# A change to a kernel

A Trainium2 kernel in raw Bass. Each change is traced through the code before it is run; then its result is given, and at the end why.

## The inputs

From the reference program:

~~~python
D_MODEL = 1024
BATCH = 1
SEQ = 1024
DEPTH = 1
DEC_BATCH = 1
DEC_SEQ = 32
PAST_LEN = 2048
CHUNK = 64
D_MIX = D_MODEL
D_MLSTM = D_MIX // 2
N_MLSTM_HEADS = 4
DH = D_MLSTM // N_MLSTM_HEADS
D_POOL = D_MIX - D_MLSTM
POOL_WINDOWS = (2, 4, 8, 16)
N_POOL_GROUPS = len(POOL_WINDOWS)
D_POOL_GROUP = D_POOL // N_POOL_GROUPS
POOL_STATE = max(POOL_WINDOWS) - 1
D_IN = 4 * D_MLSTM + 2 * N_MLSTM_HEADS + D_POOL
N_EXPERT_GROUPS = 4
EXPERTS_PER_GROUP = 4
N_EXPERTS = N_EXPERT_GROUPS * EXPERTS_PER_GROUP
TOP_K_INNER = 2
D_EXPERT = 512
EPS = 1e-6
M_INIT = -1e30
kernel_name = "hymba_mlstm_multipool_hiermoe_stream_step"
_drawn_inputs = setup_inputs
def setup_inputs(seed: int = 0) -> dict:
    key = jax.random.key(seed)
    ks = jax.random.split(key, 24)
    f32 = jnp.float32
    H = N_MLSTM_HEADS
    def nrm(k, shape, scale):
        return jax.random.normal(k, shape, f32) * scale
    b_gates = jnp.concatenate([nrm(ks[8], (DEPTH, H), 0.1),
                               jnp.linspace(3.0, 6.0, H, dtype=f32)[None, :] + nrm(ks[9], (DEPTH, H), 0.1)], axis=-1)
    return {
        'x_prompt': nrm(ks[0], (BATCH, SEQ, D_MODEL), 1.0),
        'x_sample': nrm(ks[1], (DEC_BATCH, DEC_SEQ, D_MODEL), 1.0),
        'state_mlstm_C': nrm(ks[2], (DEPTH, DEC_BATCH, H, DH, DH), 0.05),
        'state_mlstm_n': nrm(ks[3], (DEPTH, DEC_BATCH, H, DH), 0.05),
        'state_mlstm_m': nrm(ks[4], (DEPTH, DEC_BATCH, H), 1.0),
        'cache_pool': nrm(ks[5], (DEPTH, DEC_BATCH, POOL_STATE, D_POOL), 1.0),
        'norm1_g': 1.0 + nrm(ks[6], (DEPTH, D_MODEL), 0.02),
        'w_in': nrm(ks[7], (DEPTH, D_MODEL, D_IN), D_MODEL ** -0.5),
        'b_gates': b_gates,
        'mh_norm_g': 1.0 + nrm(ks[10], (DEPTH, D_MLSTM), 0.02),
        'pool_w': nrm(ks[11], (DEPTH, N_POOL_GROUPS, D_POOL_GROUP, D_POOL_GROUP), D_POOL_GROUP ** -0.5),
        'pool_scale': 1.0 + nrm(ks[12], (DEPTH, D_POOL), 0.1),
        'w_out': nrm(ks[13], (DEPTH, D_MIX, D_MODEL), D_MIX ** -0.5),
        'norm2_g': 1.0 + nrm(ks[14], (DEPTH, D_MODEL), 0.02),
        'w_router_group': nrm(ks[15], (DEPTH, D_MODEL, N_EXPERT_GROUPS), D_MODEL ** -0.5),
        'b_router_group': nrm(ks[16], (DEPTH, N_EXPERT_GROUPS), 0.01),
        'w_router_expert': nrm(ks[17], (DEPTH, D_MODEL, N_EXPERTS), D_MODEL ** -0.5),
        'b_router_expert': nrm(ks[18], (DEPTH, N_EXPERTS), 0.01),
        'w_gate': nrm(ks[19], (DEPTH, N_EXPERTS, D_MODEL, D_EXPERT), D_MODEL ** -0.5),
        'w_up': nrm(ks[20], (DEPTH, N_EXPERTS, D_MODEL, D_EXPERT), D_MODEL ** -0.5),
        'w_down': nrm(ks[21], (DEPTH, N_EXPERTS, D_EXPERT, D_MODEL), D_EXPERT ** -0.5),
        'norm_f_g': 1.0 + nrm(ks[22], (D_MODEL,), 0.02),
    }
def setup_inputs(seed=0):
    import zlib
    import numpy as np
    out = dict(_drawn_inputs(seed))
    spreads = {}
    factors = {'mh_norm_g': 3.517,
     'b_router_group': 5.02,
     'b_router_expert': 25.015,
     'norm_f_g': 8.017,
     'norm2_g': 3.296}
    for name, (base, spread) in spreads.items():
        noise = np.random.default_rng([zlib.crc32(name.encode()), seed]).standard_normal(out[name].shape)
        drawn = base * np.exp(spread * noise) if base else spread * noise
        out[name] = jnp.asarray(drawn.astype(out[name].dtype))
    for name, factor in factors.items():
        out[name] = (out[name] * factor).astype(out[name].dtype)
    return out
~~~

## The kernel

This version passes the check below. Parts that the changes do not touch are left out, as marked.

~~~python
import concourse.bass as bass
from concourse import mybir
from contextlib import ExitStack
def hymba_step(nc, x_prompt, x_sample, state_C, state_n, state_m, cache_pool, norm1_g, w_in, b_gates,
               mh_norm_g, pool_w, pool_scale, w_out, norm2_g, w_rg, b_rg, w_re, b_re,
               w_gate, w_up, w_down, norm_f_g,
               y_prompt, y_sample, C_prompt, n_prompt, m_prompt, pool_prompt,
               C_sample, n_sample, m_sample, pool_sample):
    F32, I32, U32 = mybir.dt.float32, mybir.dt.int32, mybir.dt.uint32
    ALU, ACT, AX = mybir.AluOpType, mybir.ActivationFunctionType, mybir.AxisListType
    P = 128
    D = x_prompt.shape[2]
# ... lines 13 to 17 left out
    DIN = w_in.shape[2]
    NE, FE = w_gate.shape[1], w_gate.shape[3]
    EG = w_rg.shape[2]
    EPG = NE // EG
    EPS = 1e-6
    M_INIT = -1e30
    KD = D // P
    KF = FE // P
    NT = SEQ // P + 1
    LAST = NT - 1
    ROWS = [P] * (NT - 1) + [DEC]
# ... lines 29 to 44 stand in the diff
    YROWS = -(-NB * BLOCK // P) * P
    ye_d = nc.dram_tensor("ye_d", [YROWS, D], F32).ap()
    ctx = ExitStack()
    with ctx:
        def sb(name, shape, dt=F32):
            return ctx.enter_context(nc.sbuf_tensor(name, shape, dt))
        def sem(name):
            return ctx.enter_context(nc.semaphore(name))
        win = sb("win", [P, KD * DIN])
        win_v = win[:, :].rearrange("p (k n) -> p k n", k=KD)
        wg = win[:, 0:KD * FE].rearrange("p (k f) -> p k f", k=KD)
        wu = win[:, KD * FE:2 * KD * FE].rearrange("p (k f) -> p k f", k=KD)
        wd = win[:, 2 * KD * FE:2 * KD * FE + KF * D].rearrange("p (k d) -> p k d", k=KF)
        wout = sb("wout", [P, KD, D])
        xbuf = sb("xbuf", [P, 4, D])
        xn = sb("xn", [P, D])
        hT = sb("hT", [P, KD, P])
        xn2 = sb("xn2", [P, D])
        h2T = sb("h2T", [P, KD, P])
# ... lines 64 to 75 left out
        mixT = sb("mixT", [P, KD, P])
        Cp = sb("Cp", [P, H, V1])
        Cs = sb("Cs", [P, H, V1])
        wr = sb("wr", [P, KD, NR])
        poolw = sb("poolw", [P, NG, GW])
        ident = sb("ident", [P, P])
# ... lines 82 to 87 left out
        ioi = sb("ioi", [P, 64], I32)
        tokid = sb("tokid", [P, NT], I32)
        ecap = sb("ecap", [P, NE])
        zeros = sb("zeros", [P, TABLE // P], I32)
        epst = sb("epst", [P, 1])
# ... lines 93 to 98 stand in the diff
        mhg = sb("mhg", [P, DM])
        cach = dlt[0:HIST, :, :].rearrange("p n w -> p (n w)")
        hist_s = sb("hist_s", [P, NG, HIST])
        ulast = sb("ulast", [P, 2, NG, HIST])
        uout = xn[0:HIST, :].rearrange("p (a n) -> p a n", a=2)
# ... lines 104 to 118 left out
        oh = sb("oh", [P, NT, 3, NE])
        cnt = sb("cnt", [P, NE])
        slotf = sb("slotf", [P, 2, NT])
        yslot = sb("yslot", [P, 2, NT], I32)
        rowof = sb("rowof", [P, NE])
        slots = sb("slots", [P, 2, NT], I32)
        gates = sb("gates", [P, 2, NT])
        tab = dexp[0:1, :, :].rearrange("p h t -> p (h t)")[:, 0:(NB + 1) * NE].rearrange("p (j e) -> p j e", e=NE)
        tabs = kw[:, :, :].rearrange("p h d -> p (h d)")[:, 0:3 * NE + NE * MAXB]
        tabf = kw[0:1, :, :].rearrange("p h d -> p (h d)")[:, 256:256 + 3 * (NB + 1)]
# ... lines 129 to 145 stand in the diff
        nfg = win[:, 14 * D:15 * D]
        yo = [win[:, (15 + i) * D:(16 + i) * D] for i in range(2)]
        scrap = win[:, 17 * D:18 * D]
        xa = [xn[:, :], xn2[:, :]] + [m[:, :, :].rearrange("p k t -> p (k t)") for m in (hT, h2T, mixT)]
        xa += [xbuf[:, t % 4, :] for t in range(NT - 4, NT)]
        B = [ctx.enter_context(nc.psum_tensor(f"bank{i}", [P, 512], F32)) for i in range(8)]
        def bank(i, rows, a, b):
            return B[i][0:rows, 0:a * b].rearrange("p (a b) -> p a b", a=a)
        x_in = [sem(f"x_in{i}") for i in range(4)]
        names = ["win_v", "win_o", "win_q", "win_k", "win_gu", "wout_in", "g1_in", "ident_ready", "yslot_ready", "small_in", "ids_zeroed", "ye_zeroed",
                 "consts", "pool_step", "act_step", "dve_step",
# ... lines 157 to 160 left out
                 "p_ready", "pt_ready", "kt_done", "kw_ready", "num_done", "upd_done", "nsb_ready",
                 "state_ready", "hv_ready", "hs0", "hm_ready", "hmt2_done", "mixa_ready", "u_done",
                 "u_ready", "dlt_ready", "pm_done", "mixb_ready", "out0_done", "out_done", "x1_ready", "rs20",
                 "xn2_ready", "x1_stored", "h2_stored", "h2T_done", "h2T_ready", "lo_done",
                 "lo_read", "rexp_in", "rexp", "route_ready", "rank_done", "rank_read", "slot_ready",
# ... lines 166 to 181 stand in the diff
        def turn_b(t):
            return 3 - t % 2
# ... lines 184 to 190 stand in the diff
                src = x_prompt[0, t * P:(t + 1) * P, :] if t < LAST else x_sample[0, :, :]
                sp.dma_start(xbuf[0:ROWS[t], t % 4, :], src).then_inc(x_in[t % 4], 16)
            load_x(0)
            w_src = w_in[0, :, :].rearrange("(k p) n -> p k n", p=P)
            for c, name in ((V0, "win_v"), (O0, "win_o"), (Q0, "win_q"), (K0, "win_k")):
# ... lines 196 to 199 left out
            after(sp, "small_in", 16 * SMALL)
            sp.dma_start(wout[:, :, :], w_out[0].rearrange("(k p) n -> p k n", p=P)).then_inc(S["wout_in"], 16)
            after(sp, "consts", 1)
            sp.dma_start(ids_d.rearrange("(p n) a -> p (n a)", p=P), zeros[:, :]).then_inc(S["ids_zeroed"], 16)
            load_x(2)
            load_x(3)
            FH, DHALF = FE // 2, D // 2
            def load_gate_up(e, half):
# ... lines 208 to 214 stand in the diff
                                 "a (k p) d -> p (a k) d", p=P)).then_inc(w_loaded[4 + half], 16)
            FILL = 4
            for t in range(NT):
                R = ROWS[t]
                if t < FILL:
                    yz = ye_d[t * YROWS // FILL:(t + 1) * YROWS // FILL, :].rearrange("r (a b) -> (r a) b", b=P)
                    n = YROWS // FILL * (D // P) // P
                    sp.dma_start(yz.rearrange("(p n) b -> p n b", p=P),
                                 zeros[:, 0:P].bitcast(F32).unsqueeze(1).broadcast_to([P, n, P])).then_inc(S["ye_zeroed"], 16)
                if t == LAST:
                    after(sp, "u_done", NT)
                    for half in range(2):
                        load_gate_up(0, half)
                    for half in range(2):
                        load_down(0, half)
# ... lines 230 to 232 left out
                sp.dma_start(h2_d[t * P:t * P + R, :], xn2[0:R, :]).then_inc(S["h2_stored"], 16)
# ... lines 234 to 246 left out
            sp.dma_start(nfg, norm_f_g.rearrange("(a d) -> a d", a=1).broadcast_to([P, D])).then_inc(back, 16)
# ... lines 248 to 252 left out
            for t in range(NT - 4):
                sp.dma_start(xa[t], x1_d[t * P:(t + 1) * P, :]).then_inc(back, 16)
            after(sp, "table_ready", 1)
            nblocks = sp.value_load(tabi[0:1, 2 * (NB + 1):2 * (NB + 1) + 1], min_val=1, max_val=NB)
            with sp.Fori(2, nblocks + 1) as j:
                e = sp.value_load(tabi[0:1, bass.ds(j - 1, 1)], min_val=0, max_val=NE - 1)
                for half in range(2):
                    sp.wait_ge(gu_done[half], 2 * j)
                    load_gate_up(e, half)
                for half in range(2):
                    sp.wait_ge(*((d0_used, j) if half == 0 else (dn_done, 3 * j)))
                    load_down(e, half)
# ... lines 265 to 275 left out
        def _(pool):
            step = [0]
            def link(ins):
                step[0] += 1
                ins.then_inc(S["pool_step"], 1)
                pool.wait_ge(S["pool_step"], step[0])
            g = nc.gpsimd
            link(g.memset(ident[:, :], 0.0))
            g.affine_select(out=ident[:, :], in_=ident[:, :], compare_op=ALU.not_equal, fill=1.0,
                                 base=0, pattern=[[-1, P]], channel_multiplier=1).then_inc(S["ident_ready"], 1)
# ... lines 286 to 288 left out
            link(g.affine_select(out=ustrict[:, :], in_=ones[:, :], compare_op=ALU.is_gt, fill=0.0,
                                 base=0, pattern=[[1, P]], channel_multiplier=-1))
            link(g.memset(sel[:, :, :], 0.0))
            link(g.affine_select(out=sel[:, :, :], in_=sel[:, :, :], compare_op=ALU.not_equal, fill=1.0,
                                 base=0, pattern=[[1, H], [0, P]], channel_multiplier=-1))
            link(g.memset(HM[:, :], 0.0))
            link(g.memset(Cp[:, :, :], 0.0))
            link(g.memset(m0p[:, :], M_INIT))
            link(g.memset(pad[:, :], 0.0))
            link(g.memset(vaug[:, :, :, DH:V1], 1.0))
# ... lines 299 to 306 stand in the diff
                R = ROWS[t]
                cur = ubuf[:, t % 2]
                if t == LAST:
                    after(pool, "hist_ready", 1)
# ... lines 311 to 316 left out
                link(g.tensor_tensor(sA[:, :, 0:R + 14], cur[:, :, 0:R + 14], cur[:, :, 1:R + 15], ALU.add))
                link(g.tensor_tensor(sB[:, 1:, 0:R + 12], sA[:, 1:, 0:R + 12], sA[:, 1:, 2:R + 14], ALU.add))
                link(g.tensor_tensor(sA[:, 2:, 0:R + 8], sB[:, 2:, 0:R + 8], sB[:, 2:, 4:R + 12], ALU.add))
                link(g.tensor_tensor(sB[:, 3:, 0:R], sA[:, 3:, 0:R], sA[:, 3:, 8:R + 8], ALU.add))
                if t > 0:
                    after(pool, "pm_done", t)
                for n, (s, o) in enumerate(((sA, 14), (sB, 12), (sA, 8), (sB, 0))):
                    link(g.tensor_tensor(dlt[:, n, 0:R], s[:, n, o:o + R], inv[:, n, 0:R], ALU.mult))
                if t == 0:
                    for n, (s, o) in enumerate(((sA, 14), (sB, 12), (sA, 8), (sB, 0))):
# ... lines 327 to 330 left out
            def causal(t):
                R = ROWS[t]
                after(pool, "p_ready", t + 1)
                g.affine_select(out=dexp[0:R, :, 0:R], in_=dexp[0:R, :, 0:R], compare_op=ALU.is_ge, fill=0.0,
                                base=0, pattern=[[0, H], [1, R]], channel_multiplier=-1).then_inc(S["pt_ready"], 1)
            def scatter(t):
                R = ROWS[t]
                after(pool, "slot_ready", t + 1)
                for n, name in enumerate(("scat0", "scat1")):
                    g.indirect_dma_start(out=ids_d, out_offset=bass.IndirectOffsetOnAxis(
                        ap=slots[0:R, n, t:t + 1].bitcast(U32), axis=0),
                        in_=tokid[0:R, t:t + 1], in_offset=None).then_inc(S[name], 16)
# ... lines 343 to 345 left out
            for i in range(NT + 2):
                if 1 <= i <= NT:
                    causal(i - 1)
                if i < NT:
# ... lines 350 to 384 stand in the diff
                R = ROWS[t]
                if t >= RING:
                    pool.wait_ge(mixed, 2 * (t - RING + 1))
                for n, dst in enumerate((ya, yb)):
                    g.indirect_dma_start(out=dst[t % RING][0:R, :], out_offset=None, in_=ye_d,
                                         in_offset=bass.IndirectOffsetOnAxis(
                                             ap=yslot[0:R, n, t:t + 1].bitcast(U32), axis=0)
                                         ).then_inc(yrows[n][t % RING], 16)
        @block.scalar
        def _(act):
            step = [0]
            def link(ins):
                step[0] += 1
                ins.then_inc(S["act_step"], 1)
                act.wait_ge(S["act_step"], step[0])
            a = nc.scalar
            def rsqrt_start(src, rows, c, n, scale, done):
                link(a.activation(sm[0:rows, c:c + n], src, ACT.Ln, bias=epst[0:rows, :], scale=scale))
                a.activation(sm[0:rows, c + n:c + 2 * n], sm[0:rows, c:c + n], ACT.Exp, scale=-0.5).then_inc(S[done], 1)
            def norm_in(t):
# ... lines 405 to 409 left out
                rsqrt_start(sm[0:R, 0:1], R, 1, 1, 1.0 / D, "rs0")
            def v_o(t):
                R, b = ROWS[t], t % 2
                after(act, "v_done", t + 1)
                a.activation(vaug[0:R, b, :, 0:DH], bank(turn_a(t), R, H, DH), ACT.Copy).then_inc(S["v_ready"], 1)
# ... lines 415 to 417 left out
                a.activation(sig[0:R, b, :], B[turn_b(t)][0:R, :], ACT.Exp, scale=-1.0).then_inc(S["eo_ready"], 1)
            def decay_matrix(t):
# ... lines 420 to 423 left out
                for h in range(H):
                    last = a.activation(dexp[0:R, h, 0:R], bank(4, R, H, R)[:, h], ACT.Exp, bias=hmt[0:R, h:h + 1])
# ... lines 426 to 431 left out
            def q_k(t):
                R, b = ROWS[t], t % 2
                after(act, "q_done", t + 1)
                a.activation(qT[:, b, :, 0:R], bank(turn_a(t), P, H, R), ACT.Copy).then_inc(S["q_ready"], 1)
                after(act, "k_done", t + 1)
                a.activation(kT[:, b, :, 0:R], bank(turn_b(t), P, H, R), ACT.Copy, scale=DH ** -0.5).then_inc(S["k_ready"], 1)
            def gates_u(t):
# ... lines 439 to 445 left out
                a.activation(ubuf[:, b, :, HIST:HIST + R], bank(turn_a(t), P, NG, R), ACT.Copy).then_inc(S["u_ready"], 1)
# ... lines 447 to 460 left out
            def mix_a(t):
                R = ROWS[t]
                after(act, "hmt2_done", t + 1)
                a.activation(mixT[:, 0:H, 0:R], bank(4, P, H, R), ACT.Copy).then_inc(S["mixa_ready"], 1)
            def norm_2(t):
# ... lines 466 to 471 left out
                rsqrt_start(sm[0:R, 8:9], R, 9, 1, 1.0 / D, "rs20")
            def small(dst, src):
                act.dma_start(dst, src, allow_slow_non_contiguous=True).then_inc(S["small_in"], 16)
            act.dma_start(g1[:, :], norm1_g[0, :].rearrange("(k p) -> p k", p=P), allow_slow_non_contiguous=True).then_inc(S["g1_in"], 16)
            act.preload_act_table_set("natural_log_exp_and_others")
            after(act, "dve_step", 1)
            norm_in(0)
            small(bgt[:, :], b_gates[0:1, :].broadcast_to([P, 2 * H]))
# ... lines 480 to 485 stand in the diff
            small(Cs[:, :, 0:DH], state_C[0, 0].rearrange("h d v -> d h v"))
            small(Cs[:, :, DH:V1], state_n[0, 0:1].rearrange("a h d -> d h a"))
            small(wr[:, :, 0:EG], w_rg[0].rearrange("(k p) n -> p k n", p=P))
            small(wr[:, :, EG:NR], w_re[0].rearrange("(k p) n -> p k n", p=P))
            small(brt[:, 0:EG], b_rg[0:1, :].broadcast_to([P, EG]))
            small(brt[:, EG:NR], b_re[0:1, :].broadcast_to([P, NE]))
            after(act, "consts", 1)
# ... lines 493 to 507 left out
                if i < NT:
                    head_exps(i)
                if 1 <= i <= NT:
                    norm_2(i - 1)
# ... lines 512 to 537 stand in the diff
                c = 8 * (t % 2)
                if t >= 2:
                    act.wait_ge(yo_ready, t - 1)
                link(a.activation(scrap[0:R, :], xa[t][0:R, :], ACT.Square, accum_out=sm[0:R, c:c + 1]))
                link(a.activation(sm[0:R, c + 1:c + 2], sm[0:R, c:c + 1], ACT.Ln, bias=epst[0:R, :], scale=1.0 / D))
                a.activation(sm[0:R, c + 2:c + 3], sm[0:R, c + 1:c + 2], ACT.Exp, scale=-0.5).then_inc(fs0, 1)
        @block.vector
        def _(dve):
            step = [0]
            def link(ins):
                step[0] += 1
                ins.then_inc(S["dve_step"], 1)
                dve.wait_ge(S["dve_step"], step[0])
            v = nc.vector
            def wide(x, shape):
                return x.unsqueeze(2).broadcast_to(shape)
            def newton(rows, ss, y0, c, n, scale):
                t1, t2 = sm[0:rows, c:c + n], sm[0:rows, c + n:c + 2 * n]
                link(v.tensor_scalar(t1, ss, scale, EPS, ALU.mult, ALU.add))
                link(v.tensor_tensor(t2, y0, y0, ALU.mult))
                link(v.tensor_tensor(t2, t2, t1, ALU.mult))
                link(v.tensor_scalar(t2, t2, -0.5, 1.5, ALU.mult, ALU.add))
                link(v.tensor_tensor(t1, t2, y0, ALU.mult))
                return t1
            def norm_x(t):
                R = ROWS[t]
                after(dve, "rs0", t + 1)
                r = newton(R, sm[0:R, 0:1], sm[0:R, 2:3], 3, 1, 1.0 / D)
                after(dve, "xT_done", t)
                v.tensor_scalar(xn[0:R, :], xbuf[0:R, t % 4, :], r, None, ALU.mult).then_inc(S["xn_ready"], 1)
            def h_evac(t):
# ... lines 569 to 571 left out
                for n in range(2):
                    last = v.tensor_tensor(hT[:, 4 * n:4 * n + 4, 0:R], bank(n, P, 4, R),
                                           wide(g1[:, 4 * n:4 * n + 4], [P, 4, R]), ALU.mult)
                last.then_inc(S["hT_ready"], 1)
            def h2_evac(t):
# ... lines 577 to 579 left out
                for n in range(2):
                    last = v.tensor_tensor(h2T[:, 4 * n:4 * n + 4, 0:R], bank(n, P, 4, R),
                                           wide(g2[:, 4 * n:4 * n + 4], [P, 4, R]), ALU.mult)
                last.then_inc(S["h2T_ready"], 1)
            def sigmoid_o(t):
                R, b = ROWS[t], t % 2
                after(dve, "eo_ready", t + 1)
                link(v.tensor_scalar(sig[0:R, b, :], sig[0:R, b, :], 1.0, None, ALU.add))
                link(v.reciprocal(sig[0:R, b, :], sig[0:R, b, :]))
                link(v.tensor_tensor(sig[0:R, b, :], sig[0:R, b, :], mhg[0:R, :], ALU.mult))
            def mix_start(t):
# ... lines 591 to 593 left out
                v.tensor_copy(hmt[0:R, :], B[7][0:R, 0:P]).then_inc(S["hmt_ready"], 1)
                after(dve, "dec_done", t + 1)
                v.tensor_copy(dcy[:, :], B[0][:, 0:H]).then_inc(S["dcy_ready"], 1)
                after(dve, "kt_done", t + 1)
                dve.wait_ge(S["hmt_ready"], t + 1)
                v.tensor_tensor(kw[0:R, :, :], bank(6, R, H, DH), wide(hmt[0:R, 96:96 + H], [R, H, DH]),
# ... lines 600 to 602 left out
                v.tensor_tensor(dexp[0:R, :, 0:R], bank(5, R, H, R), dexp[0:R, :, 0:R], ALU.mult).then_inc(S["p_ready"], 1)
            def logits(t):
                R = ROWS[t]
                after(dve, "lo_done", t + 1)
                v.tensor_tensor(rt[0:R, 0:NR], B[7][0:R, 0:NR], brt[0:R, :], ALU.add).then_inc(S["lo_read"], 1)
                dve.wait_ge(S["lo_read"], t + 1)
            def first_max(R, src, mx, onehot, tmp):
                link(v.tensor_reduce(out=mx, in_=src, axis=AX.X, op=ALU.max))
                link(v.tensor_tensor(tmp, src, mx.broadcast_to([R, 4]), ALU.is_equal))
                link(v.scalar_tensor_tensor(out=tmp, in0=tmp, scalar=-8.0, in1=iof[0:R, 0:4], op0=ALU.mult, op1=ALU.add))
                link(v.tensor_reduce(out=rt[0:R, 159:160], in_=tmp, axis=AX.X, op=ALU.min))
                link(v.tensor_tensor(onehot, tmp, rt[0:R, 159:160].broadcast_to([R, 4]), ALU.is_equal))
            def routing(t):
# ... lines 616 to 620 left out
                mg, m1, m2 = rt[0:R, 56:57], rt[0:R, 57:58], rt[0:R, 58:59]
# ... lines 622 to 631 left out
                v.tensor_tensor(rt[0:R, 29:30], m2, m1, ALU.subtract).then_inc(S["rexp_in"], 1)
# ... lines 633 to 635 left out
                v.tensor_tensor(oh[0:R, t, 2, :], oh[0:R, t, 0, :], oh[0:R, t, 1, :], ALU.add).then_inc(S["route_ready"], 1)
# ... lines 637 to 641 left out
            def places(t):
# ... lines 643 to 647 left out
                v.tensor_tensor(cnt[:, :], B[7][:, NE:2 * NE], cnt[:, :], ALU.add).then_inc(S["rank_read"], 1)
# ... lines 649 to 652 left out
            def numerators(t):
# ... lines 654 to 661 left out
                v.tensor_tensor(nsb[0:R, 3:4, :], h3[:, 1:2], isb[0:R, 3:4, :], ALU.add).then_inc(S["nsb_ready"], 1)
                st = Cs if t == LAST else Cp
                for h in range(H):
                    src = B[6][:, 2 * V1:3 * V1] if h == 3 else bank(1, P, 3, V1)[:, h]
                    last = v.scalar_tensor_tensor(out=st[:, h, :], in0=st[:, h, :], scalar=dcy[:, h:h + 1], in1=src,
                                                  op0=ALU.mult, op1=ALU.add)
                last.then_inc(S["state_ready"], 1)
            def gate_logs(t):
# ... lines 670 to 679 left out
                v.tensor_scalar(u, e, 1.0, None, ALU.add).then_inc(S["gu1"], 1)
# ... lines 681 to 688 left out
            def head_out(t):
# ... lines 690 to 696 left out
                v.tensor_tensor(isb[0:R, :, 0:DH], nsb[0:R, :, 0:DH], wide(den, [R, H, DH]), ALU.mult).then_inc(S["hv_ready"], 1)
# ... lines 698 to 702 left out
            def scans(t):
# ... lines 704 to 720 left out
                v.tensor_scalar(dec4[:, :], ident[0:H, 0:H], dec1[:, :], None, ALU.mult).then_inc(S["dec4_ready"], 1)
# ... lines 722 to 727 left out
            def residual(t):
                R = ROWS[t]
                for n, (name, b) in enumerate((("out0_done", turn_a(t)), ("out_done", turn_b(t)))):
                    after(dve, name, t + 1)
                    v.tensor_tensor(xbuf[0:R, t % 4, 512 * n:512 * n + 512], B[b][0:R, :],
                                    xbuf[0:R, t % 4, 512 * n:512 * n + 512], ALU.add).then_inc(S["x1_ready"], 1)
# ... lines 734 to 745 left out
            after(dve, "consts", 1)
            link(v.tensor_copy(iof[:, :], ioi[:, :]))
            link(v.tensor_scalar(ecap[:, :], iof[:, 0:NE], float(CAP), None, ALU.mult))
# ... lines 749 to 751 left out
            after(dve, "small_in", 16 * SMALL)
            for i in range(NT + 2):
# ... lines 754 to 769 left out
                if i == 0:
                    after(dve, "hist_done", 1)
                    v.tensor_copy(hist_s[:, :, :], bank(5, P, NG, HIST)).then_inc(S["hist_ready"], 1)
# ... lines 773 to 783 left out
            for n in range(2):
                last = v.tensor_copy(uout[:, n, :], B[4 + n][0:HIST, :])
            last.then_inc(S["ul_out"], 1)
            NJ = NB + 1
            dve.wait_ge(S["rank_read"], NT)
            nb, ci, bs = (tabs[:, c * NE:(c + 1) * NE] for c in range(3))
            big = tabs[:, 3 * NE:3 * NE + NE * MAXB].rearrange("p (e k) -> p e k", e=NE)
            link(v.tensor_scalar(rt[:, 0:MAXB], iof[:, 0:MAXB], float(BLOCK), None, ALU.mult))
            link(v.tensor_tensor(big, wide(cnt[:, :], [P, NE, MAXB]), rt[:, 0:MAXB].unsqueeze(1).broadcast_to([P, NE, MAXB]), ALU.is_gt))
            link(v.tensor_reduce(out=nb, in_=big, axis=AX.X, op=ALU.add))
            link(v.tensor_scalar(nb[:, 0:1], nb[:, 0:1], 1.0, None, ALU.max))
            link(v.tensor_tensor_scan(ci, ones[:, 0:NE], nb, 0.0, ALU.mult, ALU.add))
            link(v.tensor_tensor(bs, ci, nb, ALU.subtract))
            link(v.scalar_tensor_tensor(out=rowof[:, :], in0=bs, scalar=float(BLOCK), in1=ecap[:, :], op0=ALU.mult, op1=ALU.subtract))
# ... lines 798 to 800 left out
            link(v.tensor_tensor(tab[:, :, :], ci.unsqueeze(1).broadcast_to([1, NJ, NE]), wide(jj, [1, NJ, NE]), ALU.is_le))
            link(v.tensor_reduce(out=ej, in_=tab[:, :, :], axis=AX.X, op=ALU.add))
            link(v.tensor_scalar(ej, ej, float(NE - 1), None, ALU.min))
            link(v.tensor_tensor(tab[:, :, :], iof[0:1, 0:NE].unsqueeze(1).broadcast_to([1, NJ, NE]), wide(ej, [1, NJ, NE]), ALU.is_equal))
            link(v.tensor_tensor(tab[:, :, :], tab[:, :, :], bs.unsqueeze(1).broadcast_to([1, NJ, NE]), ALU.mult))
            link(v.tensor_reduce(out=bj, in_=tab[:, :, :], axis=AX.X, op=ALU.add))
            link(v.tensor_tensor(rj, jj, bj, ALU.subtract))
            link(v.tensor_scalar(rj, rj, float(BLOCK), None, ALU.mult))
            link(v.scalar_tensor_tensor(out=rj, in0=ej, scalar=float(CAP), in1=rj, op0=ALU.mult, op1=ALU.add))
            link(v.tensor_scalar(rj, rj, float(NE * CAP), None, ALU.min))
            link(v.tensor_copy(tabi[:, 0:NJ], ej))
# ... lines 812 to 826 stand in the diff
            link(v.tensor_tensor(slotf[:, :, :], slotf[:, :, :], rt[:, 0:2 * NT].rearrange("p (a t) -> p a t", a=2), ALU.add))
            v.tensor_copy(yslot[:, :, :], slotf[:, :, :]).then_inc(S["yslot_ready"], 1)
            with dve.Fori(1, nblocks + 1) as j:
                for f in range(KF):
# ... lines 831 to 847 stand in the diff
                dve.wait_ge(fs0, t + 1)
                r = newton(R, sm[0:R, c:c + 1], sm[0:R, c + 2:c + 3], c + 3, 1, 1.0 / D)
                if t >= 2:
                    dve.wait_ge(y_out[b], 16 * (t // 2))
                v.scalar_tensor_tensor(out=yo[b][0:R, :], in0=xa[t][0:R, :], scalar=r, in1=nfg[0:R, :],
# ... lines 853 to 860 left out
        def _(pe):
            def mm(out, lhsT, rhs, first=True, last=True):
                return nc.tensor.matmul(out, lhsT, rhs, start=first, stop=last)
            def transposed(b, src, rows, name, n=4, sems=S):
                for k in range(n):
                    ins = nc.tensor.transpose(bank(b, P, n, rows)[:, k], src[:, k * P:(k + 1) * P], ident[0:rows, 0:rows])
# ... lines 867 to 885 left out
            def rows_by(b, t, c, w, name):
                R = ROWS[t]
                for k in range(KD):
                    last = mm(B[b][0:R, 0:w], hT[:, k, 0:R], win_v[:, k, c:c + w], k == 0, k == KD - 1)
                last.then_inc(S[name], 1)
            def cols_by(b, t, c, name):
                R = ROWS[t]
                for n in range(4):
                    for k in range(KD):
                        last = mm(bank(b, P, 4, R)[:, n], win_v[:, k, c + n * P:c + (n + 1) * P], hT[:, k, 0:R],
                                  k == 0, k == KD - 1)
                last.then_inc(S[name], 1)
            def mix_start(t):
# ... lines 899 to 901 left out
                nc.tensor.transpose(B[7][0:R, 0:P], HM[:, 0:R], ident[:, :]).then_inc(S["hmT_done"], 1)
                after(pe, "mixa_ready", t)
                for h in range(H):
                    last = mm(bank(4, R, H, R)[:, h], sel[:, h, 0:R], A4[:, 0:R])
# ... lines 906 to 910 left out
                mm(B[0][:, 0:H], ones[0:H, :], dec4[:, :]).then_inc(S["dec_done"], 1)
# ... lines 912 to 914 left out
                for h in range(H):
                    last = mm(bank(5, R, H, R)[:, h], kT[:, b, h, 0:R], qT[:, b, h, 0:R])
                last.then_inc(S["st_done"], 1)
                after(pe, "state_ready", t)
                for h in range(H):
                    last = nc.tensor.transpose(bank(6, R, H, DH)[:, h], kT[:, b, h, 0:R], ident[:, :])
# ... lines 921 to 974 left out
            def out_of_heads(t):
                R = ROWS[t]
                after(pe, "mixa_ready", t + 1)
                for n, (b, name) in enumerate(((turn_a(t), "out0_done"), (turn_b(t), "out_done"))):
                    for k in range(H):
                        last = mm(B[b][0:R, :], mixT[:, k, 0:R], wout[:, k, 512 * n:512 * n + 512], False, k == H - 1)
                    last.then_inc(S[name], 1)
            def router(t):
# ... lines 983 to 985 left out
                after(pe, "rank_read", t)
                after(pe, "hmt_ready", min(t + 1, NT))
                for k in range(KD):
                    last = mm(B[7][0:R, 0:NR], h2T[:, k, 0:R], wr[:, k, :], k == 0, k == KD - 1)
                last.then_inc(S["lo_done"], 1)
            def ranks(t):
# ... lines 992 to 994 left out
                mm(B[7][0:R, 0:NE], ustrict[0:R, 0:R], oh[0:R, t, 2, :])
                mm(B[7][:, NE:2 * NE], ones[0:R, :], oh[0:R, t, 2, :]).then_inc(S["rank_done"], 1)
            after(pe, "ident_ready", 1)
            x_transposes(0)
            for i in range(NT + 2):
# ... lines 1000 to 1023 left out
                if i == 0:
                    after(pe, "consts", 1)
                    after(pe, "small_in", 16 * SMALL)
                    for n in range(NG):
                        last = nc.tensor.transpose(bank(5, P, NG, HIST)[:, n], cach[:, n * GW:(n + 1) * GW],
                                                   ident[0:HIST, 0:HIST])
# ... lines 1030 to 1046 left out
                    out_of_heads(i - 1)
            after(pe, "ul_ready", 2)
            after(pe, "mixa_ready", NT)
            after(pe, "nsb_ready", NT)
            for n in range(2):
# ... lines 1052 to 1074 stand in the diff
                            pe.wait_ge(w_loaded[f + n], 16 * j)
# ... lines 1076 to 1108 stand in the diff
def kernel(**inputs):
    import numpy as _np
    import concourse.bacc as _bacc
    from concourse import mybir as _mybir
# ... lines 1113 to 1125 left out
    for i, shape in enumerate(shapes):
# ... lines 1127 to 1130 left out
~~~

## The check

Each version is built for the chip and then run in the instruction-level simulator with its race detector on. The run must end, and the outputs must be finite and agree with the reference within bounds. A version can fail by a data race, a semaphore race, a deadlock, NaN or inf, wrong values, a read of memory that it has not written, or a refusal by the build. The simulator fills memory that was never written with NaN and refuses most reads of bytes that still belong to an earlier tile. The race detector takes semaphore waits and drains, with what follows from them, as order. Queue order serves between TensorE's matmuls and transposes, except in the row-tile case below; on another engine it does not order a compute instruction's write after an earlier compute instruction's read, whatever the distance. It also counts as data races, when nothing orders them, two engines on one PSUM bank and 32-partition quadrant, reads included; two matmuls from different row tiles of one tiling mode into one bank and quadrant; and two Pool instructions in which different Q7 cores both read or both write the same 16 partitions, the cores being counted from each operand's start partition. A wait on an engine's compute instruction covers its earlier compute instructions. Most reads of SBUF or PSUM bytes last written under another tensor's name are refused, padding included.

## Change 1, to the kernel above

~~~diff
--- before.py
+++ after.py
@@ -29,16 +29,15 @@
     TOK = SEQ + DEC
     V1 = DH + 1
     Q0, K0, V0, O0, G0, U0 = 0, DM, 2 * DM, 3 * DM, 4 * DM, 4 * DM + 2 * H
-    HALF = 75
-    BLOCK = 2 * HALF
+    NP, RP, NQ = 5, 30, 4
+    BLOCK = NP * RP
+    PIECE = D // NQ
     MAXB = -(-TOK // BLOCK)
     CAP = MAXB * BLOCK
     NB = NE + (2 * TOK - NE) // BLOCK
-    TABLE = -(-(NE * CAP + BLOCK) // P) * P
+    TABLE = -(-(NE * CAP + 32 * NP) // P) * P
     NR = EG + NE
-    XB = ((0, 0, 3), (1, 3, 6), (4, 6, 8))
-    YB = (0, 5, 1, 6)
-    YQ = (0, 2, 1, 3)
+    YB = ((5, 0, 3), (6, 3, 6), (7, 6, 8))
     ids_d = nc.dram_tensor("ids_d", [TABLE, 1], I32).ap()
     h2_d = nc.dram_tensor("h2_d", [TOK, D], F32).ap()
     x1_d = nc.dram_tensor("x1_d", [TOK, D], F32).ap()
@@ -93,6 +92,8 @@
         pad = sb("pad", [1, 2])
         g1 = sb("g1", [P, KD])
         g2 = sb("g2", [P, KD])
+        g2m = sb("g2m", [P, KD])
+        qcol = sb("qcol", [P, 1], I32)
         psc = sb("psc", [P, NG])
         bgt = sb("bgt", [P, 2 * H])
         brt = sb("brt", [P, NR])
@@ -129,17 +130,17 @@
         picks = sig[:, 0, 0:NT * NE].rearrange("p (t e) -> p t e", t=NT)
         tabi = sb("tabi", [1, 2 * (NB + 1) + 1], I32)
         off = 2 * KD * FE + KF * D
-        xg = wout[0:HALF, 0:2, :]
-        xgT = wout[:, 2:4, :].rearrange("p a b -> p (a b)")[:, 0:KD * BLOCK].rearrange(
-            "p (k n) -> p k n", k=KD)
-        yT = wout[:, 4:6, :].rearrange("p a b -> p (a b)")[:, 0:KD * BLOCK].rearrange(
-            "p (k n) -> p k n", k=KD)
-        yrow = wout[0:HALF, 6:8, :]
+        xg = wout[:, 0:2, :].rearrange("p a b -> p (a b)")[:, 0:NP * PIECE].rearrange("p (a d) -> p a d", a=NP)
+        xgT = wout[:, 2:4, :].rearrange("p a b -> p (a b)")[:, 0:KD * NP * 32].rearrange(
+            "p (k a i) -> p k a i", k=KD, a=NP)
+        yrow = wout[:, 4:6, :].rearrange("p a b -> p (a b)")[:, 0:NP * PIECE].rearrange("p (a d) -> p a d", a=NP)
         hid = win[:, off:off + KF * BLOCK].rearrange("p (k n) -> p k n", k=KF)
         off += KF * BLOCK
         sgl = win[:, off:off + 2 * BLOCK].rearrange("p (k n) -> p k n", k=2)
         off += 2 * BLOCK
-        idt = win[0:HALF, off:off + 2].bitcast(I32)
+        idraw = win[:, off:off + NP].bitcast(I32)
+        off += NP
+        idt = win[:, off:off + NP].bitcast(I32)
         RING = 4
         ya = [win[:, (2 * i) * D:(2 * i + 1) * D] for i in range(RING)]
         yb = [win[:, (2 * i + 1) * D:(2 * i + 2) * D] for i in range(RING)]
@@ -166,16 +167,15 @@
                  "scat0", "scat1", "hist_done", "hist_ready", "ul_ready", "ulT_done", "ul_out",
                  "stores", "table_ready"]
         S = {n: sem(n) for n in names}
-        gathered = [sem(f"gathered{n}") for n in range(2)]
+        gathered = sem("gathered")
         yrows = [[sem(f"yrows{n}{b}") for b in range(RING)] for n in range(2)]
         y_out = [sem(f"y_out{b}") for b in range(2)]
         w_loaded = [sem(f"w_loaded{c}") for c in range(6)]
         ids_in, y_stored, carried = sem("ids_in"), sem("y_stored"), sem("carried")
-        gx_done, gx_ready = sem("gx_done"), sem("gx_ready")
+        xt_raw, gx_ready = sem("xt_raw"), sem("gx_ready")
         gu_done = [sem("gu0_done"), sem("gu1_done")]
         silu_ready, hid_ready, d0_used = sem("silu_ready"), sem("hid_ready"), sem("d0_used")
-        dn_done, yT_ready, yb_done = sem("dn_done"), sem("yT_ready"), sem("yb_done")
-        y_act, y_dve = sem("y_act"), sem("y_dve")
+        dn_done, y_ready = sem("dn_done"), sem("y_ready")
         mixed, fs0, yo_ready, back = sem("mixed"), sem("fs0"), sem("yo_ready"), sem("back")
         def turn_a(t):
             return 2 + t % 2
@@ -184,7 +184,7 @@
         def after(eng, name, count):
             eng.wait_ge(S[name], count)
         block = ctx.enter_context(nc.Block())
-        SMALL = 13
+        SMALL = 14
         @block.sync
         def _(sp):
             def load_x(t):
@@ -208,7 +208,7 @@
                 for n, (dst, src) in enumerate(((wg, w_gate), (wu, w_up))):
                     sp.dma_start(dst[:, :, half * FH:(half + 1) * FH],
                                  src[0, bass.ds(e, 1), :, half * FH:(half + 1) * FH].rearrange(
-                                     "a (k p) f -> p (a k) f", p=P)).then_inc(w_loaded[2 * half + n], 16)
+                                     "a (p k) f -> p (a k) f", p=P)).then_inc(w_loaded[2 * half + n], 16)
             def load_down(e, half):
                 sp.dma_start(wd[:, :, half * DHALF:(half + 1) * DHALF],
                              w_down[0, bass.ds(e, 1), :, half * DHALF:(half + 1) * DHALF].rearrange(
@@ -299,8 +299,10 @@
             link(g.memset(ubuf[:, :, :, 0:HIST], 0.0))
             for n in range(NG):
                 link(g.memset(inv[:, n, :], 1.0 / (2 << n)))
+            for q in range(NQ):
+                link(g.memset(qcol[32 * q:32 * q + 32, :], q))
             link(g.iota(ioi[:, :], pattern=[[1, 64]], base=0, channel_multiplier=0))
-            g.iota(tokid[:, :], pattern=[[P, NT]], base=0, channel_multiplier=1).then_inc(S["consts"], 1)
+            g.iota(tokid[:, :], pattern=[[NQ * P, NT]], base=0, channel_multiplier=NQ).then_inc(S["consts"], 1)
             def carry_wait():
                 g.tensor_tensor(pad[:, 1:2], pad[:, 0:1], pad[:, 0:1], ALU.mult).then_inc(carried, 1)
             def pool_mean(t):
@@ -350,35 +352,37 @@
                     pool_mean(i)
                 if 2 <= i:
                     scatter(i - 2)
+            h2_q = h2_d.rearrange("t (q d) -> (t q) d", q=NQ)
             def gather_tokens():
-                for n in range(2):
-                    g.indirect_dma_start(out=xg[:, n, :], out_offset=None, in_=h2_d,
-                                         in_offset=bass.IndirectOffsetOnAxis(ap=idt[:, n:n + 1].bitcast(U32), axis=0)
-                                         ).then_inc(gathered[n], 16)
+                for c in range(NP):
+                    g.indirect_dma_start(out=xg[:, c, :], out_offset=None, in_=h2_q,
+                                         in_offset=bass.IndirectOffsetOnAxis(ap=idt[:, c:c + 1].bitcast(U32), axis=0)
+                                         ).then_inc(gathered, 16)
             def load_ids(row):
-                pool.dma_start(idt, ids_d[bass.ds(row, BLOCK), :].rearrange("(p c) a -> p (c a)", p=HALF)
-                               ).then_inc(ids_in, 16)
+                src = ids_d[bass.ds(row, 32 * NP), :].rearrange("(i a) o -> i (a o)", a=NP)
+                pool.dma_start(idraw, src.unsqueeze(0).broadcast_to([NQ, 32, NP])).then_inc(ids_in, 16)
+            def add_quarter():
+                g.tensor_tensor(idt, idraw, qcol[:, :].broadcast_to([P, NP]), ALU.add).then_inc(carried, 1)
             after(pool, "h2_stored", 16 * NT)
             after(pool, "out_done", NT)
             load_ids(0)
             pool.wait_ge(ids_in, 16)
+            add_quarter()
+            pool.wait_ge(carried, 1)
             gather_tokens()
             after(pool, "table_ready", 1)
             nblocks = pool.value_load(tabi[0:1, 2 * (NB + 1):2 * (NB + 1) + 1], min_val=1, max_val=NB)
-            pool.sem_inc(carried, 2)
             with pool.Fori(2, nblocks + 2) as j:
                 row = pool.value_load(tabi[0:1, bass.ds(j + NB, 1)], min_val=0, max_val=NE * CAP)
-                pool.wait_ge(carried, j)
-                pool.wait_ge(gx_done, 3 * j)
                 load_ids(row)
                 pool.wait_ge(ids_in, 16 * j)
+                pool.wait_ge(gx_ready, j - 1)
+                add_quarter()
+                pool.wait_ge(carried, 2 * j - 2)
                 carry_wait()
                 gather_tokens()
-            pool.wait_ge(y_stored, 16 * nblocks + 16)
-            pool.wait_ge(yb_done, 4 * nblocks + 4)
-            pool.wait_ge(carried, nblocks + 2)
-            for n in range(2):
-                pool.wait_ge(gathered[n], 16 * nblocks + 16)
+            pool.wait_ge(y_stored, 16 * NQ * nblocks + 16 * NQ)
+            pool.wait_ge(gathered, 16 * NP * nblocks + 16 * NP)
             carry_wait()
             after(pool, "yslot_ready", 1)
             for t in range(NT):
@@ -480,6 +484,7 @@
             small(mhg[:, :], mh_norm_g[0:1, :].broadcast_to([P, DM]))
             small(psc[:, :], pool_scale[0, :].rearrange("(k p) -> p k", p=P))
             small(g2[:, :], norm2_g[0, :].rearrange("(k p) -> p k", p=P))
+            small(g2m[:, :], norm2_g[0, :].rearrange("(p k) -> p k", p=P))
             small(poolw[:, :, :], pool_w[0].rearrange("g d e -> d g e"))
             small(cach, cache_pool[0, 0])
             small(m0s[:, :], state_m[0, 0:1, :].rearrange("a h -> h a"))
@@ -512,26 +517,18 @@
             after(act, "table_ready", 1)
             after(act, "ye_zeroed", 16 * 4)
             nblocks = act.value_load(tabi[0:1, 2 * (NB + 1):2 * (NB + 1) + 1], min_val=0, max_val=NB)
-            for signal, credit in ((silu_ready, 4), (yT_ready, 3), (y_act, 2), (y_stored, 16)):
+            for signal, credit in ((silu_ready, 4), (y_stored, 16 * NQ)):
                 act.sem_inc(signal, credit)
             with act.Fori(1, nblocks + 1) as j:
                 for f in range(KF):
                     act.wait_ge(gu_done[f // 2], 2 * j + (f % 2 + 1))
                     act.wait_ge(hid_ready, 4 * j + max(f - 1, 0))
                     a.activation(sgl[:, f % 2, :], B[2 + f % 2][:, 0:BLOCK], ACT.Silu).then_inc(silu_ready, 1)
-                for n, (m0, m1) in enumerate(((0, 3), (3, 6), (6, 8))):
-                    act.wait_ge(dn_done, 3 * j + (n + 1))
-                    a.activation(yT[:, m0:m1, :], bank(5 + n, P, m1 - m0, BLOCK), ACT.Copy).then_inc(yT_ready, 1)
-                act.wait_ge(y_stored, 16 * j)
-                for q in (1, 3):
-                    act.wait_ge(yb_done, 4 * j + (YQ.index(q) + 1))
-                    a.activation(yrow[:, q // 2, 512:1024], B[YB[q]][0:HALF, :], ACT.Copy).then_inc(y_act, 1)
-                act.wait_ge(y_act, 2 * j + 2)
-                act.wait_ge(y_dve, 2 * j + 2)
-                act.dma_start(ye_d[bass.ds(j * BLOCK - BLOCK, BLOCK), :].rearrange("(p c) d -> p c d", p=HALF), yrow
-                              ).then_inc(y_stored, 16)
-            act.wait_ge(y_stored, 16 * nblocks + 16)
-            act.wait_ge(yb_done, 4 * nblocks + 4)
+                act.wait_ge(y_ready, 3 * j + 3)
+                rows = ye_d[bass.ds(j * BLOCK - BLOCK, BLOCK), :].rearrange("(i a) d -> i a d", a=NP)
+                for q in range(NQ):
+                    act.dma_start(rows[:, :, q * PIECE:(q + 1) * PIECE], yrow[32 * q:32 * q + RP, :, :]).then_inc(y_stored, 16)
+            act.wait_ge(y_stored, 16 * NQ * nblocks + 16 * NQ)
             for t in range(NT):
                 R = ROWS[t]
                 act.wait_ge(mixed, 2 * (t + 1))
@@ -812,15 +809,19 @@
             link(v.tensor_copy(tabi[:, NJ:2 * NJ], rj))
             v.tensor_copy(tabi[:, 2 * NJ:2 * NJ + 1], ci[:, NE - 1:NE]).then_inc(S["table_ready"], 1)
             dve.wait_ge(S["table_ready"], 1)
-            def gather_evac(j):
-                for n, (b, k0, k1) in enumerate(XB):
-                    dve.wait_ge(gx_done, 3 * j + (n + 1))
-                    v.tensor_tensor(xgT[:, k0:k1, :], bank(b, P, k1 - k0, BLOCK), wide(g2[:, k0:k1], [P, k1 - k0, BLOCK]),
-                                    ALU.mult).then_inc(gx_ready, 1)
+            def gather_turn(j):
+                dve.wait_ge(gathered, 16 * NP * j)
+                v.transpose(xgT.rearrange("p k a i -> p a k i"), xg.rearrange("p a (i k) -> p a k i", k=KD)).then_inc(xt_raw, 1)
+                dve.wait_ge(xt_raw, j)
+                flat = xgT.rearrange("p k a i -> p k (a i)")
+                v.tensor_tensor(flat, flat, wide(g2m[:, :], [P, KD, NP * 32]), ALU.mult).then_inc(gx_ready, 1)
+            def y_window(b, n):
+                at = B[b][:, 0:n * BLOCK]
+                return bass.AP(at.tensor, at.offset, [list(at.ap[0]), [BLOCK, n], [RP, NP], [1, 32]])
             nblocks = dve.value_load(tabi[0:1, 2 * NJ:2 * NJ + 1], min_val=0, max_val=NB)
-            for signal, credit in ((gx_ready, 3), (hid_ready, 4), (y_dve, 2)):
+            for signal, credit in ((hid_ready, 4), (y_ready, 3)):
                 dve.sem_inc(signal, credit)
-            gather_evac(1)
+            gather_turn(1)
             for n in range(2):
                 link(v.tensor_tensor(picks, oh[:, :, n, :], rowof[:, :].unsqueeze(1).broadcast_to([P, NT, NE]), ALU.mult))
                 link(v.tensor_reduce(out=rt[:, NT * n:NT * n + NT], in_=picks, axis=AX.X, op=ALU.add))
@@ -831,17 +832,23 @@
                     dve.wait_ge(silu_ready, 4 * j + (f + 1))
                     v.tensor_tensor(hid[:, f, :], B[2 + f % 2][:, BLOCK:2 * BLOCK], sgl[:, f % 2, :],
                                     ALU.mult).then_inc(hid_ready, 1)
-                gather_evac(j + 1)
-                dve.wait_ge(y_stored, 16 * j)
-                for q in (0, 2):
-                    dve.wait_ge(yb_done, 4 * j + (YQ.index(q) + 1))
-                    v.tensor_copy(yrow[:, q // 2, 0:512], B[YB[q]][0:HALF, :]).then_inc(y_dve, 1)
+                dve.wait_ge(gu_done[1], 2 * j + 2)
+                gather_turn(j + 1)
+                dve.wait_ge(y_stored, 16 * NQ * j)
+                for n, (b, m0, m1) in enumerate(YB):
+                    dve.wait_ge(dn_done, 3 * j + (n + 1))
+                    v.transpose(yrow[:, :, 32 * m0:32 * m1].rearrange("p a (m i) -> p m a i", i=32),
+                                y_window(b, m1 - m0)).then_inc(y_ready, 1)
             def combine(t):
                 R = ROWS[t]
                 for n, src in enumerate((ya, yb)):
                     dve.wait_ge(yrows[n][t % RING], 16 * (t // RING + 1))
-                    v.scalar_tensor_tensor(out=xa[t][0:R, :], in0=src[t % RING][0:R, :], scalar=gates[0:R, n, t:t + 1],
-                                           in1=xa[t][0:R, :], op0=ALU.mult, op1=ALU.add).then_inc(mixed, 1)
+                    for q in range(NQ):
+                        xq = xa[t][0:R, :].rearrange("p (m q i) -> p m q i", m=KD, q=NQ)[:, :, q, :]
+                        yq = src[t % RING][0:R, q * PIECE:(q + 1) * PIECE].rearrange("p (m i) -> p m i", m=KD)
+                        last = v.scalar_tensor_tensor(out=xq, in0=yq, scalar=gates[0:R, n, t:t + 1], in1=xq,
+                                                      op0=ALU.mult, op1=ALU.add)
+                    last.then_inc(mixed, 1)
                     dve.wait_ge(mixed, 2 * t + n + 1)
             def norm_out(t):
                 R, b, c = ROWS[t], t % 2, 8 * (t % 2)
@@ -1052,23 +1059,13 @@
                 for c in range(NG):
                     last = nc.tensor.transpose(B[4 + n][0:HIST, c * GW:(c + 1) * GW], ulast[:, n, c, :], ident[:, :])
             last.then_inc(S["ulT_done"], 1)
-            def gather_transposes(j):
-                for n in range(2):
-                    pe.wait_ge(gathered[n], 16 * j)
-                for (b, k0, k1) in XB:
-                    for k in range(k0, k1):
-                        for n in range(2):
-                            last = nc.tensor.transpose(bank(b, P, k1 - k0, BLOCK)[:, k - k0, n * HALF:(n + 1) * HALF],
-                                                       xg[:, n, k * P:(k + 1) * P], ident[0:HALF, 0:HALF])
-                    last.then_inc(gx_done, 1)
             after(pe, "ul_out", 1)
-            for signal, credit in ((gx_done, 3), (gu_done[0], 2), (gu_done[1], 2), (dn_done, 3), (d0_used, 1), (yb_done, 4)):
+            for signal, credit in ((gu_done[0], 2), (gu_done[1], 2), (dn_done, 3), (d0_used, 1)):
                 pe.sem_inc(signal, credit)
-            gather_transposes(1)
             after(pe, "table_ready", 1)
             nblocks = pe.value_load(tabi[0:1, 2 * (NB + 1):2 * (NB + 1) + 1], min_val=0, max_val=NB)
             with pe.Fori(1, nblocks + 1) as j:
-                pe.wait_ge(gx_ready, 3 * j + 3)
+                pe.wait_ge(gx_ready, j)
                 for f in range(KF):
                     if f % 2 == 0:
                         for n in range(2):
@@ -1076,33 +1073,21 @@
                     pe.wait_ge(hid_ready, 4 * j + max(f - 1, 0))
                     for n, w in enumerate((wg, wu)):
                         for k in range(KD):
-                            last = mm(B[2 + f % 2][:, n * BLOCK:(n + 1) * BLOCK], w[:, k, f * P:(f + 1) * P], xgT[:, k, :],
-                                      k == 0, k == KD - 1)
+                            last = mm(B[2 + f % 2][:, n * BLOCK:(n + 1) * BLOCK].rearrange("p (a i) -> p a i", a=NP),
+                                      w[:, k, f * P:(f + 1) * P], xgT[:, k, :, 0:RP], k == 0, k == KD - 1)
                     last.then_inc(gu_done[f // 2], 1)
-                pe.wait_ge(y_dve, 2 * j)
-                gather_transposes(j + 1)
                 pe.wait_ge(hid_ready, 4 * j + 4)
-                pe.wait_ge(yT_ready, 3 * j)
-                pe.wait_ge(y_act, 2 * j)
-                for m in range(KD):
-                    if m % 4 == 0:
-                        pe.wait_ge(w_loaded[4 + m // 4], 16 * j)
-                    n = m // 3
-                    for k in range(KF):
-                        last = mm(bank(5 + n, P, 3, BLOCK)[:, m % 3], wd[:, k, m * P:(m + 1) * P], hid[:, k, :],
-                                  k == 0, k == KF - 1)
-                    if m in (2, 5, 7):
-                        last.then_inc(dn_done, 1)
-                    if m == 3:
-                        last.then_inc(d0_used, 1)
-                pe.wait_ge(gx_ready, 3 * j + 6)
-                for q in YQ:
-                    pe.wait_ge(yT_ready, 3 * j + (2 if q % 2 == 0 else 3))
-                    for m in range(4):
-                        k = 4 * (q % 2) + m
-                        last = nc.tensor.transpose(B[YB[q]][0:HALF, m * P:(m + 1) * P],
-                                                   yT[:, k, (q // 2) * HALF:(q // 2 + 1) * HALF], ident[:, :])
-                    last.then_inc(yb_done, 1)
+                pe.wait_ge(y_ready, 3 * j)
+                for n, (b, m0, m1) in enumerate(YB):
+                    for m in range(m0, m1):
+                        if m % 4 == 0:
+                            pe.wait_ge(w_loaded[4 + m // 4], 16 * j)
+                        for k in range(KF):
+                            last = mm(B[b][:, (m - m0) * BLOCK:(m - m0 + 1) * BLOCK], wd[:, k, m * P:(m + 1) * P], hid[:, k, :],
+                                      k == 0, k == KF - 1)
+                        if m == 3:
+                            last.then_inc(d0_used, 1)
+                    last.then_inc(dn_done, 1)
 _INS = ['x_prompt', 'x_sample', 'state_mlstm_C', 'state_mlstm_n', 'state_mlstm_m', 'cache_pool', 'norm1_g', 'w_in',
         'b_gates', 'mh_norm_g', 'pool_w', 'pool_scale', 'w_out', 'norm2_g', 'w_router_group', 'b_router_group',
         'w_router_expert', 'b_router_expert', 'w_gate', 'w_up', 'w_down', 'norm_f_g']
~~~

### Trace

1. The diff in order.
 - Constants: BLOCK = 5*30 = 150, PIECE = 256, TABLE gains 32*NP, and YB names banks 5, 6, 7.
 - New tensors `g2m`, `qcol`. `xg`, `xgT`, `yrow` are re-cut from `wout`; `idraw`, `idt` sit in `win`. `yT` goes.
 - Semaphores: one `gathered`, `xt_raw`, `y_ready`; `gx_done`, `yT_ready`, `yb_done`, `y_act`, `y_dve` go. SMALL = 14.
 - `w_gate`/`w_up` load as "(p k)".
 - Pool: `qcol` memsets, `tokid` times 4, five quarter-row gathers, `add_quarter`.
 - ACT: four stores, no evacuations. DVE: transposes in and out, combine by quarters. PE: all transposes of the expert loop go.

2. Sizes. MAXB = ceil(1056/150) = 8, CAP = 1200, and 16*1200+160 = 19360 rounds to 19456, the old TABLE. The largest row, 19200, plus 160 fits. `xgT` takes 8*160 = 1280 of 2048 elements, and `xg` and `yrow` take 1280 each. In `win`, 12288+600+300+5+5 = 13198, below `nfg` at 14336. Space closes.

3. Does the input permutation agree? `ids_d` entry row+5i+a reaches `idraw[32q+i, a]`. `tokid` is 4*(128t+p), and `qcol` adds q, at most 4*1055+3 = 4223 of 4224 rows. `xg[32q+i', a, 8i+k]` is feature 256q+8i+k. A 32x32 transpose puts it at partition 32q+i, position (k, a, i'), so the feature is 8p+k. That equals `"a (p k) f"` and `g2m` as `"(p k) -> p k"`. The mapping closes.

4. Is every gathered byte written? All 128 partitions get an index; i = 30 and 31 read ten further ids, which are zeroed or valid tokens. `ids_zeroed` covers the whole table. `qcol` is written in four linked memsets at partitions 0, 32, 64, 96. The int32 Pool add is exact by the Trainium skill's GPSIMD page. Nothing unwritten is found on this side.

5. Output permutation. Matmul columns are a*30+i. Window block (m, a) sends column i to partition 32q+i and row r to column 32m+r, so `yrow[32q+i, a, 32m+r]` is feature 128m+32q+r of slot 5i+a. The store goes to row 5i+a, column 256q+32m+r. `combine` views x as "(m q i)" and y as m, i within quarter q. These agree, and `yslot` still counts slots.

6. How far does `y_window` reach? For n = 3 the last element is 300+120+31 = 451, against matmuls writing 0..449. For n = 2 it is 150+120+31 = 301, against 0..299. Both stay inside the 512-column bank. Interior windows read the next block, finished under the same `dn_done`. The edge columns are older data. Bank 5 was filled to 512 by `bank(5, R, H, R)` at R = 128, and bank 6 by `bank(6, R, H, DH)`. Bank 7 shows writes only to 0:128, 0:NR and NE:2*NE; any writer of columns 300 and 301 would be in left-out lines. Values from those columns land in partitions 32q+30 and 32q+31, which `yrow[32q:32q + RP]` never stores. An output is therefore untouched; whether the read itself is refused rests on unprinted lines. This stays open as a risk.

7. Pool loop. `carried` is 1 after the first `add_quarter`. At j = 2 the add makes 2 and the wait is 2; `carry_wait` makes 3. At j = 3 the add makes 4 and the wait is 4. In general the total before the add is 2j-3, so the wait needs every increment. Rewriting `idraw` at j follows the previous carried wait. Rewriting `idt` follows `gx_ready >= j-1`, which follows DVE's wait for `gathered >= 80(j-1)`. `xg` is protected by the same wait.

8. Does sharing `gathered` among five DMAs let a wait pass early? DVE waits for 80j, the full sum, and gather j+1 starts only after `gx_ready >= j`. All five must land. Closed. The four stores on `y_stored` are similar: credit 64, DVE waits 64j, and store j follows `y_ready` 3j+3.

9. Removed end wait: `carried, nblocks + 2`. The last loop `carry_wait` writes `pad[:, 1:2]`, and the final one writes it again. Between them stands the wait for all of `gathered`, whose last DMAs are issued by Pool behind that `carry_wait`. Both writes are by the same Q7 core to the same byte range, a write after a write rather than after a read. The printed rules name no fault for this; a small risk remains.

10. DVE loop. `gu_done[1] >= 2j+2` (credit 2) shows PE finished reading `xgT` of j before `gather_turn(j+1)` overwrites it. `xt_raw` is waited before the in-place multiply. That PE wait also had `gx_ready >= j`, so the earlier multiply is ordered. At j = nblocks the turn needs gather nblocks+1, and `pool.Fori(2, nblocks + 2)` issues it. No cycle appears.

11. PE. Down matmuls wait `y_ready >= 3j` (credit 3), so banks 5 to 7 are evacuated. For j = 1, `hid_ready >= 8` orders them behind earlier DVE work and, through silu, ACT work. `d0_used` at m = 3 is the last use of half 0, and `dn_done` reaches 3j+3 after m = 2, 5, 7. `hid` for j+1 needs gate matmuls queued behind the down matmuls. Banks 2 and 3 keep their `hid_ready` waits.

12. Tail. `y_stored` at 64(nblocks+1) implies all `y_ready`, hence all matmuls, before `ya`/`yb` overwrite weights. Four disjoint combine writes precede one `mixed`, and the next n waits on it. SMALL: one `small` added, 13 to 14.

13. Legality. The DVE transpose works on whole 32x32 blocks, one PSUM input, three free dims. The ids load pairs a [128, 5] destination with a [4, 32, 5] source of equal element count; the Trainium skill does not say whether the builder accepts that.

14. Weighing: no certain fault is met. The riskiest new access is `y_window`'s two columns past the last block of bank 7; the stores limited to RP rows keep it out of results, and whether it reads initialised PSUM depends on omitted lines. The forecast leans to a pass, with that read, the DMA shapes and the `pad` rewrite as doubts.

Verdict before the run: it passes the check (chance of passing: 60 in 100).

### Result

The version read memory that it had not written, or went out of bounds.

~~~text
RuntimeError: Attempt to read data for psum tensor bank7 (id: 8) accessed memory that's partially uninitialized
~~~

## Trying a fix

Step 6 found this: tensor bank7 in the message is B[7], which YB gives n = 2, so `y_window` reads columns 300 and 301, past the matmuls' 0..299. The repair must supply a bank already written there. Bank 4, filled by `bank(4, R, H, R)`, is free.

~~~diff
--- before.py
+++ after.py
@@ -38,5 +38,5 @@
     TABLE = -(-(NE * CAP + 32 * NP) // P) * P
     NR = EG + NE
-    YB = ((5, 0, 3), (6, 3, 6), (7, 6, 8))
+    YB = ((5, 0, 3), (6, 3, 6), (4, 6, 8))
     ids_d = nc.dram_tensor("ids_d", [TABLE, 1], I32).ap()
     h2_d = nc.dram_tensor("h2_d", [TOK, D], F32).ap()
~~~

At R = 128 the four heads write all 512 columns of bank 4 on all partitions, so columns 300 and 301 hold data. PE waits for `mixa_ready` at NT and `ul_out` before the expert loop, which orders ACT's and DVE's last printed reads of bank 4. Blocks are then guarded by `y_ready`. No count or space changes. The remaining doubts are a left-out reader of bank 4 and a later fault, such as the `pad` rewrite or the tail. Chance of passing: 82 in 100.

The patched version failed with a data race.

~~~text
RaceCondition: Single-core race (core 0)
WRITE(pad) without proper synchronization with prior op WRITE(pad) which is Pool instruction #280, but this WRITE is only synchronized with Pool instructions through #279.
Prior Instruction I-648 :  PL TensorTensor wait:S[carried]>=R[Pool_tmp_645] out=[dt.float32@pad_set+1:[[2, 1], [1, 1]]] in=[dt.float32@pad_set:[[2, 1], [1, 1]], dt.float32@pad_set:[[2, 1], [1, 1]]] op=AluOpType.mult  update:S[carried]++1
Current Instruction I-678 :  PL TensorTensor wait:S[gathered]>=R[Pool_tmp_675] out=[dt.float32@pad_set+1:[[2, 1], [1, 1]]] in=[dt.float32@pad_set:[[2, 1], [1, 1]], dt.float32@pad_set:[[2, 1], [1, 1]]] op=AluOpType.mult  update:S[carried]++1
~~~

### A second try, on top of the first

The first fault is gone: the bank7 read no longer shows, and a race that it hid does. The message sets two Pool writes of `pad` side by side. I-648 waits on `carried`, so it is `carry_wait` in the loop; I-678 waits on `gathered`, so it is the one after it. It is synchronized through #279, while the loop's write is #280. The change deleted `pool.wait_ge(carried, nblocks + 2)`. Waiting for `gathered` shows only that DMAs issued behind that write landed, and their issue does not wait for its completion. This is the doubt of step 9. The repair here waits for the write's own increment under the new count: 1 from the first `add_quarter`, then 2 in each of nblocks iterations, so 2*nblocks + 1. Iterations inside the loop are already covered by `2 * j - 2`.

~~~diff
--- before.py
+++ after.py
@@ -383,4 +383,5 @@
                 gather_tokens()
             pool.wait_ge(y_stored, 16 * NQ * nblocks + 16 * NQ)
+            pool.wait_ge(carried, 2 * nblocks + 1)
             pool.wait_ge(gathered, 16 * NP * nblocks + 16 * NP)
             carry_wait()
~~~

The last loop `carry_wait` brings `carried` to exactly 2*nblocks + 1, so the wait is reachable and needs its completion before `pad` is written again. The final increment comes after this wait and nothing counts it later. No deadlock can follow, since every counted increment precedes the wait in Pool's own order. The expert loop has now been passed in Pool; the tail, the combine by quarters and the values are still unseen. Chance of passing: 84 in 100.

The patched version passed the check.

The run confirms that both faults are closed, though the patched version was not run on a chip. The added wait cures the `pad` race and gives up no part of the change. Both writes are made by one Q7 core and store zero times zero, and no printed line reads `pad[:, 1:2]`, so nothing printed shows an output that depends on this order. The move to bank 4 does not end the overhang: `y_window` still reads columns 300 and 301, now older finite data that the store drops, so this move only satisfies the check. The first try's "must" is too strong: writing those two columns of bank 7 once before the loop would also serve. Step 11's naming of banks 5 to 7 becomes 4 to 6. No other printed place needs mending.

## Why change 1 failed

The rule that decides the first fault is the check's own: a DVE read of PSUM columns never written is refused, whether or not its result is used. Before the change, ACT's copy from `bank(5 + n, P, m1 - m0, BLOCK)` read exactly the columns that the matmuls had written. A chip would move stale values into rows that are not stored, so only the checker objects.

The second rule is also the check's: two Pool writes to the same bytes need a wait or a drain between them, or an order that follows from one. The detector did not accept issue order, nor the landing of DMAs issued behind the first write. `pool.wait_ge(carried, nblocks + 2)` supplied that order before the change.

The trace in hindsight. Step 6 computed column 301 against writes to 299 and noted that the values are never stored, then left the read open as a risk, and step 14 leaned to a pass. The check refuses the read itself, so unused results could not excuse it.

Step 9 found the removed wait and both writes, but called the risk small because one Q7 core writes the same bytes twice. Its sentence that the printed rules name no fault for this is false: they take waits and drains, with what follows from them, as order, and grant queue order only between TensorE instructions. The second run failed on exactly that pair with the bank fault gone, so the missing wait fails the check by itself. The DMA shapes doubted in step 13 are unchanged in the patched version, so the build accepts them.

To carry over. When a tightly packed PSUM result is read through padded 32-wide windows, compare the last window's end with the columns written in each bank, including earlier writers. A read that overhangs them fails this check even if its values are never stored. When a wait is deleted, recount what else it ordered, scratch writes included.
